# A change to a kernel

A Trainium2 kernel in Tile for eight cores. Each change is traced through the code before it is run; then its result is given, and at the end why.

## The inputs

From the reference program:

~~~python
D_MODEL = 1024
BATCH = 1
SEQ = 512
DEPTH = 2
GRID_W = 64
CTX_LEN = 256
HEAD_DIM = 64
N_Q_HEADS = 8
N_KV_HEADS = 2
Q_PER_KV = N_Q_HEADS // N_KV_HEADS
ATTN_WIDTH = N_Q_HEADS * HEAD_DIM
KV_WIDTH = N_KV_HEADS * HEAD_DIM
WINDOW = 128
BLOCK = 128
ROPE_BASE = 10000.0
POOL_WINDOWS = (2, 4, 8, 16)
POOL_GROUP = 64
POOL_WIDTH = POOL_GROUP * len(POOL_WINDOWS)
CONV_WIDTH = 256
CONV_K = 31
N_BRANCH = 3
SPLIT_POOL = POOL_WIDTH
SPLIT_Q = SPLIT_POOL + ATTN_WIDTH
SPLIT_K = SPLIT_Q + KV_WIDTH
SPLIT_V = SPLIT_K + KV_WIDTH
SPLIT_CONV = SPLIT_V + 2 * CONV_WIDTH
IN_WIDTH = SPLIT_CONV + N_BRANCH * D_MODEL
D_FF = 4 * D_MODEL
ALPHA = (2 * DEPTH) ** 0.25
BETA = (8 * DEPTH) ** -0.25
LN_EPS = 1e-5
NEG = -1e30
kernel_name = "hybrid_pool_swa_conformer_deepnorm_dit"
_drawn_inputs = setup_float32
def setup_float32(seed: int = 0) -> dict:
    key = jax.random.key(0)
    ks = jax.random.split(key, 32)
    f = jnp.float32
    D = D_MODEL
    def nrm(k, shape, s):
        return jax.random.normal(k, shape, f) * s
    return {
        "x": nrm(ks[0], (BATCH, SEQ, D), 1.0),
        "c": nrm(ks[1], (BATCH, D), 1.0),
        "ctx": nrm(ks[2], (BATCH, CTX_LEN, D), 1.0),
        "c_ctx": nrm(ks[3], (D,), 1.0),
        "w_mod": nrm(ks[4], (DEPTH, D, 6 * D), 0.5 * D ** -0.5),
        "b_mod": nrm(ks[5], (DEPTH, 6 * D), 0.02),
        "w_in": nrm(ks[6], (DEPTH, D, IN_WIDTH), D ** -0.5),
        "b_in": nrm(ks[7], (DEPTH, IN_WIDTH), 0.02),
        "pool_w": nrm(ks[8], (DEPTH, len(POOL_WINDOWS), POOL_GROUP, POOL_GROUP), POOL_GROUP ** -0.5),
        "pool_scale": 1.0 + nrm(ks[9], (DEPTH, POOL_WIDTH), 0.02),
        "w_pool_out": nrm(ks[10], (DEPTH, POOL_WIDTH, D), POOL_WIDTH ** -0.5),
        "attn_sink": nrm(ks[11], (DEPTH, N_Q_HEADS), 0.5),
        "w_attn_out": nrm(ks[12], (DEPTH, ATTN_WIDTH, D), ATTN_WIDTH ** -0.5),
        "conv_w": nrm(ks[13], (DEPTH, CONV_K, CONV_WIDTH), CONV_K ** -0.5),
        "conv_b": nrm(ks[14], (DEPTH, CONV_WIDTH), 0.02),
        "conv_ln_g": 1.0 + nrm(ks[15], (DEPTH, CONV_WIDTH), 0.02),
        "conv_ln_b": nrm(ks[16], (DEPTH, CONV_WIDTH), 0.02),
        "w_conv_out": nrm(ks[17], (DEPTH, CONV_WIDTH, D), CONV_WIDTH ** -0.5),
        "w_out": nrm(ks[18], (DEPTH, D, D), BETA * D ** -0.5),
        "ln1_g": 1.0 + nrm(ks[19], (DEPTH, D), 0.02),
        "ln1_b": nrm(ks[20], (DEPTH, D), 0.02),
        "w_mlp1": nrm(ks[21], (DEPTH, D, D_FF), D ** -0.5),
        "b_mlp1": nrm(ks[22], (DEPTH, D_FF), 0.02),
        "w_mlp2": nrm(ks[23], (DEPTH, D_FF, D), BETA * D_FF ** -0.5),
        "b_mlp2": nrm(ks[24], (DEPTH, D), 0.02),
        "ln2_g": 1.0 + nrm(ks[25], (DEPTH, D), 0.02),
        "ln2_b": nrm(ks[26], (DEPTH, D), 0.02),
    }
def setup_float32(seed=0):
    import zlib
    import numpy as np
    out = dict(_drawn_inputs(seed))
    spreads = {}
    factors = {'ctx': 8.0,
     'c_ctx': 4.197,
     'b_mod': 3.352,
     'b_in': 8.0,
     'pool_scale': 8.0,
     'attn_sink': 8.0,
     'w_attn_out': 2.76,
     'conv_b': 8.0,
     'conv_ln_g': 8.0,
     'conv_ln_b': 8.0,
     'b_mlp1': 8.0,
     'b_mlp2': 8.0}
    for name, (base, spread) in spreads.items():
        noise = np.random.default_rng([zlib.crc32(name.encode()), seed]).standard_normal(out[name].shape)
        drawn = base * np.exp(spread * noise) if base else spread * noise
        out[name] = __import__('jax').numpy.asarray(drawn.astype(out[name].dtype))
    for name, factor in factors.items():
        out[name] = (out[name] * factor).astype(out[name].dtype)
    return out
def setup_inputs():
    return {k: jnp.asarray(v).astype(jnp.bfloat16) for k, v in setup_float32(0).items()}
~~~

## The kernel

This version passes the check below. Parts that the changes do not touch are left out, as marked.

~~~python
import ml_dtypes
import numpy as np
from concourse import bass, mybir
BF = mybir.dt.bfloat16
F32 = mybir.dt.float32
AF = mybir.ActivationFunctionType
ALU = mybir.AluOpType
AX = mybir.AxisListType
RG = [list(range(8))]
ALPHA = 4.0 ** 0.25
EPS = 1e-5
NEG = -1e30
NG = 3
T = 256
f = 32
CTX = 2
NWARM = 6
def input_shard_spec():
    m = ("core_a", "core_b", "hbm")
    return {
        "w_mod": (None, m, None),
        "ctx": (None, m, None),
        "c": (None, m),
        "c_ctx": (m,),
        "w_mlp1": (None, None, m),
        "b_mlp1": (None, m),
        "w_mlp2": (None, m, None),
    }
def _tables():
    bf = ml_dtypes.bfloat16
    a = np.arange(128)
    ident = np.eye(128, dtype=np.float32)
    up = np.where(a[:, None] < a[None, :], NEG, 0.0).astype(np.float32)
    lo = np.where(a[:, None] > a[None, :], NEG, 0.0).astype(np.float32)
    swap = np.zeros((128, 128), np.float32)
    swap[a, a ^ 16] = 1.0
    mi = (a[:, None] % 64 == np.arange(64)[None, :]).astype(np.float32)
    gm = (a[:, None] // 32 == np.arange(4)[None, :]).astype(np.float32)
    cb = np.concatenate([ident, up, lo, swap, mi, gm], axis=1).astype(bf)
    t = np.arange(512)
    inv = 10000.0 ** (-np.arange(16, dtype=np.float64) / 16)
    d = np.arange(64)
    pos = np.where(d[:, None] < 32, (t // 64)[None, :], (t % 64)[None, :])
    ang = pos * inv[d % 16][:, None]
    sgn = np.where((d % 32) < 16, 1.0, -1.0)[:, None]
    cos = np.cos(ang)
    sin = np.sin(ang) * sgn
    rope = np.concatenate([np.concatenate([cos, cos], 0), np.concatenate([sin, sin], 0)], 1).astype(bf)
    icnt = np.zeros((8, 768), np.float32)
    taps = np.zeros((8, 2, 16), np.float32)
    for r in range(8):
        w = (2, 4, 8, 16)[r // 2]
        for off, L in ((0, 512), (512, 256)):
            tt = np.arange(L)
            lo_ = np.clip(tt - w // 2, 0, L)
            hi_ = np.clip(tt + w - w // 2, 0, L)
            icnt[r, off:off + L] = 1.0 / (hi_ - lo_)
        for s in range(15 - w // 2, 15 + w - w // 2):
            taps[r, s % 2, s // 2] = 1.0
    return cb, rope, icnt, taps.reshape(8, 32).astype(bf)
def v1(n):
    return .06 + n / 960
def v2(n):
    return .065 + n / 1920
def sc(n):
    return .095 + n / 1200
class Tok:
    __slots__ = ("t",)
    def __init__(self, t=0.0):
        self.t = t
class Ev:
    def __init__(self):
        self.tok = None
    def set(self, tok):
        self.tok = tok
TICK = 3.4133
T0 = 19.3
KINDS = ("qkv", "conv", "dwconv", "attn", "gates", "convnorm", "pool", "phase2", "mlp", "phase4")
PRIO = {}
# ... lines 80 to 93 left out
BIAS = 0.002
PRIO_X = {"modB": 21.9, "late": 29.1, "w0": 38.6, "w1": 30.6}
ORDER = [0, 1, 2]
LAT = {"PE": 0.2, "V": 0.14, "S": 0.16, "CD": 0.38, "D": 1.9, "P": 0.2}
class Sched:
    def __init__(self, banks):
        self.free_at = {"PE": 0.0, "V": 0.0, "S": 0.0, "D": 0.0, "P": 0.0}
        self.banks = [0.0] * banks
        self.threads = []
        self.n = 0
        self.cols = {}
        self.hot = {}
    def rate(self, i):
        if self.cols.get(i - 1, 0.0) < 3060:
            self.hot[i] = 0
            return 0.5
        self.hot[i] = self.hot.get(i - 1, 0) + 1
        return 1.0 if self.hot[i] == 1 else 0.8125
    def pe(self, t, work):
        while work > 1e-6:
            i = int(t / TICK + 1e-9)
            r = self.rate(i)
            w = min(work, ((i + 1) * TICK - t) * r)
            self.cols[i] = self.cols.get(i, 0.0) + w * 2200
            work -= w
            t = t + w / r + 1e-7
        return t
    def add(self, gen, prio):
        self.n += 1
        th = [prio, self.n, gen, None]
        self.threads.append(th)
        self.step(th, None)
    def step(self, th, val):
        try:
            th[3] = th[2].send(val)
        except StopIteration:
            th[3] = None
            self.threads.remove(th)
    def est(self, th):
        r = th[3]
        if isinstance(r, Ev):
            return None if r.tok is None else -1.0
        if r[0] == "ps":
            keep = 2 if th[2].__name__ in ("gates", "mlp") else 0
            if len(self.banks) <= keep:
# ... lines 139 to 149 left out
    def free(self, tok):
        self.banks.append(tok.t)
    def run(self):
        while self.threads:
# ... lines 154 to 172 left out
            r = th[3]
            if r[0] == "ps":
                self.banks.remove(min(self.banks))
                self.step(th, Tok(t))
            else:
                e, dur = r[0], r[1]
# ... lines 179 to 184 left out
                self.free_at["D" if e == "CD" else e] = end
                self.step(th, Tok(end + LAT[e]))
def kernel(tc, ins, outs):
    nc = tc.nc
# ... lines 189 to 192 left out
    icnt_d = nc.inline_tensor(icnt_np, name="tab_icnt")
    taps_d = nc.inline_tensor(taps_np, name="tab_taps")
    pid = nc.sync.partition_id()
    gpid = nc.gpsimd.partition_id()
    nc.scalar.preload_act_table_set("natural_log_exp_and_others")
    E = mybir.EngineType
    with tc.sbuf_pool(name="wp", bufs=1) as wp, tc.sbuf_pool(name="ap", bufs=1) as ap, \
            tc.sbuf_pool(name="tp", bufs=1) as tp, tc.psum_pool(name="pp", bufs=8) as pp:
        with tc.manual_schedule(engines={E.PE, E.DVE, E.Activation, E.SP}):
            _emit(tc, nc, ins, out, wp, ap, tp, pp, pid, gpid, cb_d, rope_d, icnt_d, taps_d)
def _emit(tc, nc, ins, out, wp, ap, tp, pp, pid, gpid, cb_d, rope_d, icnt_d, taps_d):
    V, S, PE, dma, gdma = nc.vector, nc.scalar, nc.tensor, nc.sync.dma_start, nc.gpsimd.dma_start
    sch = Sched(8)
    last_pe = [None]
    def mm(*a, **k):
        last_pe[0] = PE.matmul(*a, **k)
    def psum(dt=F32):
        n = 512 if dt == F32 else 1024
        t_ = pp.tile([128, n], dt, name="ps_f" if dt == F32 else "ps_b", tag="ps")
        return t_
    x = ins["x"][0]
    xt = ap.tile([96, 1024], BF, name="xt", tag="ff0")
    dma(out=xt[0:64, :], in_=x.rearrange("(g s) d -> g s d", g=2)[:, bass.ds(pid * 32, 32), :])
    sdma = S.dma_start
    c2 = wp.tile([2, 128], BF, name="c2")
    sdma(out=c2[0:1, :], in_=ins["c"][:, :])
    sdma(out=c2[1:2, :], in_=ins["c_ctx"][:].unsqueeze(0))
    sdma(out=xt[64:96, :], in_=ins["ctx"][0])
    cb = wp.tile([128, 580], BF, name="cb")
    sdma(out=cb[:, 0:128], in_=cb_d[:, 0:128])
# ... lines 223 to 225 left out
    def mod_pieces(l):
        t_ = wp.tile([128, 6144], BF, name=f"wmod{l}", tag="wmod")
        wmod[l] = t_
        src = ins["w_mod"][l]
        return [(lambda h=h: dma(out=t_[:, h * 1024:(h + 1) * 1024], in_=src[:, h * 1024:(h + 1) * 1024]), .79) for h in range(6)]
    def win_pieces(l):
        wi = wp.tile([128, 8, 672], BF, name=f"win{l}", tag="wmod" if l else "win0")
        win[l] = wi
        src = ins["w_in"][l].rearrange("(k p) c -> p k c", p=128)
        ps = [(0, 64, pid * 64 + 256, .73), (64, 64, (pid // 4) * 64 + 768, .73), (128, 64, (pid // 4) * 64 + 896, .73),
              (192, 32, pid * 32 + 1024, .45), (224, 32, pid * 32, .45), (256, 32, pid * 32 + 1280, .45)]
        r = [(lambda o=o, n=n, c=c: dma(out=wi[:, :, o:o + n], in_=src[:, :, bass.ds(c, n)]), d) for o, n, c, d in ps]
        for h in range(2):
            r.append((lambda h=h: dma(out=wi[:, h * 4:h * 4 + 4, 288:672], in_=src[:, h * 4:h * 4 + 4, bass.ds(pid * 384 + 1536, 384)]), 1.16))
        return r
    def wb_pieces(l):
        t_ = wp.tile([128, 8, 1024], BF, name=f"wb{l}", tag="wb")
        wb[l] = t_
        a = ins["w_attn_out"][l].rearrange("(r i p) n -> i r p n", i=4, p=16)
        c = ins["w_conv_out"][l].rearrange("(r i p) n -> i r p n", i=2, p=16)
        po = ins["w_pool_out"][l].rearrange("(k p) n -> p k n", p=128)
        r = [(lambda i=i: dma(out=t_[:, i, :], in_=a[i]), .79) for i in range(4)]
        r += [(lambda i=i: dma(out=t_[:, 4 + i, :], in_=c[i]), .79) for i in range(2)]
        r += [(lambda i=i: dma(out=t_[:, 6 + i, :], in_=po[:, i, :]), .79) for i in range(2)]
        return r
    def big_pieces(store, l, nm, src, K, n, step):
        t_ = wp.tile([128, K, n], BF, name=f"{nm}{l}", tag=nm)
        store[l] = t_
        s_ = src.rearrange("(k p) n -> p k n", p=128)
        return [(lambda h=h: dma(out=t_[:, h:h + step, :], in_=s_[:, h:h + step, :]), step * n * 256 / 334e3) for h in range(0, K, step)]
    win, wb, wo, w1, w2 = {}, {}, {}, {}, {}
    rA = wp.tile([32, 128], BF, name="rA")
    rB = wp.tile([105, 128], BF, name="rB")
    rM = wp.tile([96, 128], BF, name="rM")
    nc.gpsimd.memset(rA[:], 0.0)
    nc.gpsimd.memset(rB[96:105, :], 0.0)
    b = ins["b_in"]
    gdma(out=rM[:], in_=ins["b_mod"].rearrange("l (k p) -> (l k) p", p=128))
    gp4 = gpid // 4
    gdma(out=rA[18:20, 0:64], in_=b[:, bass.ds(gpid * 64 + 256, 64)])
    gdma(out=rA[18:20, 64:128], in_=b[:, bass.ds(gp4 * 64 + 768, 64)])
    gdma(out=rA[20:22, 0:32], in_=b[:, bass.ds(gpid * 32 + 1024, 32)])
    gdma(out=rA[20:22, 32:64], in_=b[:, bass.ds(gpid * 32, 32)])
    gdma(out=rA[24:26, 0:64], in_=b[:, bass.ds(gp4 * 64 + 896, 64)])
    skb = wp.tile([128, 2], BF, name="skb")
    taps = wp.tile([128, 2, 16], BF, name="taps")
    bd = wp.tile([128, 2, 2, 256], BF, name="bd")
    pw1 = wp.tile([128, 2, 2, 64], BF, name="pw1")
    def small_params(after):
        def gdma(**k):
            i_ = nc.gpsimd.dma_start(**k)
            tc.add_manual_dep(i_.ins, after.ins.name, mybir.DependencyInfo(mybir.DependencyClass.Sync, mybir.DependencyReason.DATA),
                              reason="after the first exchanges")
        gdma(out=rB[100:103, :], in_=b[1, bass.ds(gpid * 384 + 1536, 384)].rearrange("(k p) -> k p", p=128))
        gdma(out=rB[103:105, 64:96], in_=ins["conv_b"][:, bass.ds(gpid * 32, 32)])
        nc.gpsimd.memset(taps[:], 0.0)
        for s in range(2):
            for l in range(2):
                gdma(out=taps[s * 64:s * 64 + 32, l, 0:16 - s],
                     in_=ins["conv_w"][l][s:31:2, :].rearrange("t c -> c t")[bass.ds(gpid * 32, 32), :])
                if l == 0:
                    for l2 in range(2):
                        gdma(out=taps[s * 64 + 32:s * 64 + 64, l2, :],
                             in_=taps_d[bass.ds(gpid, 1), s * 16:(s + 1) * 16].to_broadcast([32, 16]))
        for l in range(2):
            gdma(out=skb[:, l:l + 1], in_=ins["attn_sink"][l][bass.ds(gpid, 1)].unsqueeze(0).to_broadcast([128, 1]))
        for q, nm in ((92, "conv_ln_g"), (96, "conv_ln_b")):
            for l in range(2):
                gdma(out=rB[q + 2 * l:q + 2 * l + 2, :].rearrange("i (r p) -> i r p", p=16),
                     in_=ins[nm][l].rearrange("(r i p) -> i r p", i=2, p=16))
        for l in range(2):
            for i in range(2):
                gdma(out=pw1[:, l, i, :], in_=ins["pool_w"][l].rearrange("g (h i q) d -> i (g h) q d", h=2, i=2)[i])
        for l in range(2):
            for i in range(2):
                nc.gpsimd.tensor_tensor(bd[:, l, i, :].rearrange("p (g d) -> p g d", g=4),
                                        pw1[:, l, i, :].unsqueeze(1).to_broadcast([128, 4, 64]),
                                        cb[:, 576:580].unsqueeze(2).to_broadcast([128, 4, 64]), op=ALU.mult)
    rope = wp.tile([128, 1024], BF, name="rope")
    icnt = wp.tile([128, 768], F32, name="icnt")
    mp0, wp0 = mod_pieces(0), win_pieces(0)
    for fn, _ in mp0[0:2] + wp0[0:6]:
        fn()
    cb_rest()
    for i, nm in enumerate(("ln1_g", "ln1_b", "ln2_g", "ln2_b", "b_mlp2")):
        dma(out=rB[i * 16:i * 16 + 16, :], in_=ins[nm].rearrange("l (k p) -> (l k) p", p=128))
    dma(out=rB[80:88, :], in_=ins["b_mlp1"].rearrange("l (k p) -> (l k) p", p=128))
    dma(out=rB[88:92, :], in_=ins["pool_scale"].rearrange("l (k p) -> (l k) p", p=128))
    loaded = {}
    def loader():
        misc = [(lambda: dma(out=rope[:], in_=rope_d[:]), .8),
                (lambda: dma(out=icnt[96:128, :], in_=icnt_d[bass.ds(pid, 1), :].to_broadcast([32, 768])), .3)]
        plan = [("m0", lambda: misc + wp0[6:] + mp0[2:], None), ("wb0", lambda: wb_pieces(0), None), ("wo0", lambda: big_pieces(wo, 0, "wo", ins["w_out"][0], 8, 1024, 2), None),
                ("w10", lambda: big_pieces(w1, 0, "w1", ins["w_mlp1"][0], 8, 512, 4), None),
                ("w20", lambda: big_pieces(w2, 0, "w2", ins["w_mlp2"][0], 4, 1024, 2), None),
                ("wm1", lambda: mod_pieces(1), "mod0c"),
                ("win1", lambda: win_pieces(1), "mod1"),
                ("wb1", lambda: wb_pieces(1), "p2done"),
                ("wo1", lambda: big_pieces(wo, 1, "wo", ins["w_out"][1], 8, 1024, 2), None),
                ("w11", lambda: big_pieces(w1, 1, "w1", ins["w_mlp1"][1], 8, 512, 4), "mlpdone"),
                ("w21", lambda: big_pieces(w2, 1, "w2", ins["w_mlp2"][1], 4, 1024, 2), None)]
        for nm, mk, gate in plan:
            if gate:
                yield evs[gate]
            for fn, d in mk():
                tok = yield ("D", d, [])
                i_ = fn()
                if last_pe[0] is not None:
                    tc.add_manual_dep(i_.ins, last_pe[0].ins.name,
                                      mybir.DependencyInfo(mybir.DependencyClass.Sync, mybir.DependencyReason.DATA),
                                      reason="pace the load")
            loaded[nm].set(tok)
    for nm in ("m0", "wb0", "wo0", "w10", "w20", "wm1", "win1", "wb1", "wo1", "w11", "w21"):
        loaded[nm] = Ev()
    evs = {k: Ev() for k in ("sk", "dg", "mod0", "mod0c", "mod1", "p2done", "mlpdone")}
    ones = wp.tile([128, 1], BF, name="ones")
    V.memset(ones[:], 1.0)
    onesD = wp.tile([128, 128], BF, name="onesD")
    V.memset(onesD[:], 1.0 / 1024)
    onesC = wp.tile([128, 128], BF, name="onesC")
    V.memset(onesC[:], 1.0 / 256)
    eps = wp.tile([128, 1], F32, name="eps")
    V.memset(eps[:], EPS)
    def bc(p8, k=8):
        return p8.unsqueeze(2).to_broadcast([128, k, f])
    def bm(pf, k=8):
        return pf.unsqueeze(1).to_broadcast([128, k, f])
    def k8(ps_):
        return ps_[:, 0:8 * f].rearrange("p (c t) -> p c t", t=f)
    cf = wp.tile([2, 128], F32, name="cf")
# ... lines 356 to 359 left out
    sc2 = wp.tile([2, 128], BF, name="sc2")
# ... lines 361 to 363 left out
    scT = wp.tile([128, 2], BF, name="scT")
    S.activation(scT[:], pst[:, 0:2], AF.Copy)
    pm0 = psum()
    def compute_mod(l, pm, c0, c1):
        for c in range(c0, c1):
            mm(pm[:, (c - c0) * 2:(c - c0) * 2 + 2], wmod[l][:, c * 128:(c + 1) * 128], scT[:], start=True, stop=True)
    def share_mod(l, pm, c0, c1):
        n = (c1 - c0) * 2
        mine = wp.tile([128, n], F32, name=f"mmine{l}{c0}")
        V.tensor_copy(mine[:], pm[:, 0:n])
        allm = ap.tile([128, 8, n], F32, name=f"mall{l}{c0}", tag=f"oam{l}{c0}")
        with tc.collective(replica_groups=RG, shared_outs=[allm[:]], sems=1, stream="mod") as cc:
            (rv,) = cc.sems
            inc = cc.remote_dma_broadcast_einops(allm[:], mine[:], remote_sem=rv, repeat="R p e -> S p R e")
            cc.wait_inc(rv, inc, acquire=[allm[:]])
        return allm
    def spread_mod(l, allm, c0, c1):
        v0, v1 = c0 // 8, c1 // 8
        m = mods[l]
        for t in range(2):
            V.tensor_reduce(m[:, t, v0:v1, :].rearrange("p v k -> p (v k)"),
                            allm[:].rearrange("p r (e t) -> p t e r", t=2)[:, t], axis=AX.X, op=ALU.add)
        V.tensor_tensor(m[:, :, v0:v1, :].rearrange("p t v k -> p t (v k)"), m[:, :, v0:v1, :].rearrange("p t v k -> p t (v k)"),
                        prM[:, l, c0:c1].unsqueeze(1).to_broadcast([128, 2, c1 - c0]), op=ALU.add)
    mods = {l: wp.tile([128, 2, 6, 8], F32, name=f"mod{l}") for l in range(2)}
    st = wp.tile([96, 2, 6], F32, name="st")
# ... lines 390 to 392 left out
    mv = wp.tile([96, 2], F32, name="mv")
    V.bn_aggr(mv[:], st[:])
    rs = wp.tile([96, 1], F32, name="rs")
    S.activation(rs[:], mv[:, 1:2], AF.Ln, bias=eps[0:96, :])
    S.activation(rs[:], rs[:], AF.Exp, scale=-0.5)
    allm0 = share_mod(0, pm0, 0, 16)
    gdma(out=rA[20:22, 64:96], in_=b[:, bass.ds(gpid * 32 + 1280, 32)])
    gdma(out=rA[12:15, :], in_=b[0, bass.ds(gpid * 384 + 1536, 384)].rearrange("(k p) -> k p", p=128))
    xn = ap.tile([96, 1024], BF, name="xn", tag="ff1")
    V.tensor_scalar(xn[:], xt[:], mv[:, 0:1], rs[:], op0=ALU.subtract, op1=ALU.mult)
# ... lines 403 to 413 left out
    for g in order:
        n_ = tp.tile([128, 8, f], BF, name="n0", tag=f"h{g}")
        src = pn[:, 0:768].rearrange("p (k t) -> p k t", t=96)[:, :, g * 32:(g + 1) * 32]
        if g == 0:
            S.activation(n_[:], src, AF.Copy)
        else:
            V.tensor_copy(n_[:], src)
        Hn[g] = ap.tile([128, 8, 8, f], BF, name=f"Hn{g}", tag=f"P{g}")
        with tc.collective(replica_groups=RG, shared_outs=[Hn[g][:]], sems=1, stream=f"g{g}") as cc:
            (rv,) = cc.sems
            inc = cc.remote_dma_broadcast_einops(
                Hn[g][:].rearrange("p r k f -> p r (k f)"), n_[:].rearrange("p k f -> p (k f)"),
                remote_sem=rv, repeat="R p e -> S p R e")
            cc.wait_inc(rv, inc, acquire=[Hn[g][:]])
    pwm = psum()
    ptm = psum(BF)
    PE.transpose(ptm[:, 0:96], rM[:], ident[0:96, 0:96])
    prM = wp.tile([128, 2, 48], F32, name="prM")
    V.tensor_copy(prM[:].rearrange("p l c -> p (l c)"), ptm[:, 0:96])
    for v in (1, 4):
        V.tensor_scalar(prM[:, :, v * 8:v * 8 + 8], prM[:, :, v * 8:v * 8 + 8], 1.0, None, op0=ALU.add)
    for k in range(8):
        PE.transpose(px[:, k * 96:(k + 1) * 96], xt[:, k * 128:(k + 1) * 128], ident[0:96, 0:96])
    for i in range(NWARM):
        PE.matmul(pwm[:], ident[0:96, :], xn[:, 0:512], start=True, stop=True)
    spread_mod(0, allm0, 0, 16)
    for g in order:
        X[g] = ap.tile([128, 8, f], BF, name=f"X{g}", tag=f"X{g}")
        V.tensor_copy(X[g][:], px[:, 0:768].rearrange("p (k t) -> p k t", t=96)[:, :, g * 32:(g + 1) * 32])
    pt = psum(BF)
    PE.transpose(pt[:, 0:32], rA[:], ident[0:32, 0:32])
    prA = wp.tile([128, 32], F32, name="prA")
    for t0 in sch.free_at:
        sch.free_at[t0] = T0
    gb = {}
    prm = {}
    prB = wp.tile([128, 105], F32, name="prB")
    sk = wp.tile([128, 2], F32, name="sk")
    dg = wp.tile([128, 2, 16, 64], BF, name="dg")
    def late_params():
        yield Ev0
        yield ("V", 0.2, [Tok(T0 + 9.5)])
        V.tensor_copy(sk[:], skb[:])
        evs["sk"].set(Tok(T0 + 9.5))
        for l in range(2):
            for hh in range(2):
                t = yield ("V", 0.6, [Tok(T0 + 9.5)])
                V.tensor_tensor(dg[:, l, hh * 8:hh * 8 + 8, :], mi.unsqueeze(1).to_broadcast([128, 8, 64]),
                                taps[:, l, hh * 8:hh * 8 + 8].unsqueeze(2).to_broadcast([128, 8, 64]), op=ALU.mult)
            if l == 0:
                evs["dg"].set(t)
                p = yield ("ps", "PE", [Tok(T0 + 12)])
                pB = psum(BF)
                yield ("PE", 0.1, [Tok(T0 + 12)])
                PE.transpose(pB[:, 0:105], rB[:], ident[0:105, 0:105])
                t = yield ("V", 0.2, [Tok(T0 + 12)])
                V.tensor_copy(prB[:], pB[:, 0:105])
                sch.free(t)
                evs["late"].set(t)
    Ev0 = Ev()
    evs["late"] = Ev()
    def gbias(l):
        t_ = wp.tile([128, 2, 8], F32, name=f"gb{l}")
        V.tensor_tensor(t_[:], mods[l][:, :, 5, :], prB[:, 64 + 8 * l:72 + 8 * l].unsqueeze(1).to_broadcast([128, 2, 8]), op=ALU.mult)
        gb[l] = t_
    def modB():
        yield loaded["m0"]
        for l, c0, c1, w_, e in ((0, 16, 48, "m0", "mod0"), (1, 0, 48, "wm1", "mod1")):
            tw = yield loaded[w_]
            p = yield ("ps", "PE", [tw])
            pm = psum()
            t = yield ("PE", .03 * (c1 - c0), [tw])
            compute_mod(l, pm, c0, c1)
            if l == 0:
                evs["mod0c"].set(t)
            t = yield ("V", 0.15, [t])
            allm = share_mod(l, pm, c0, c1)
            sch.free(t)
            t = yield ("CD", 1.1, [t])
            yield evs["late"]
            t = yield ("V", 1.2, [t])
            spread_mod(l, allm, c0, c1)
            gbias(l)
            evs[e].set(t)
    def layer_norm(u, k, on, tu, g):
        p = yield ("ps", "PE", [tu])
        pm = psum()
        t = yield ("PE", .027 * k, [tu], 1)
        for i in range(k):
            mm(pm[:, 0:f], on[:], u[:, i, :], start=(i == 0), stop=(i == k - 1))
        t = yield ("V", v1(k * f), [t])
        d = tp.tile([128, 8, f], BF, name="ln_d", tag=f"ln_d{g}")
        V.tensor_tensor(d[:, 0:k, :], u[:, 0:k, :], bm(pm[:, 0:f], k), op=ALU.subtract)
        sch.free(t)
        q = tp.tile([128, 8, f], BF, name="ln_q", tag=f"ln_q{g}")
        t = yield ("S", sc(k * f), [t])
        S.activation(q[:, 0:k, :], d[:, 0:k, :], AF.Square)
        p = yield ("ps", "PE", [t])
        pv = psum()
        t = yield ("PE", .027 * k, [t], 1)
# ... lines 514 to 516 left out
        r = tp.tile([128, f], F32, name="ln_r", tag=f"ln_r{g}")
# ... lines 518 to 520 left out
        rb = tp.tile([128, f], BF, name="ln_rb", tag=f"ln_rb{g}")
        S.activation(rb[:], r[:], AF.Exp, scale=-0.5)
        t = yield ("V", v2(k * f), [t])
        n = tp.tile([128, 8, f], BF, name="ln_n", tag=f"ln_q{g}")
# ... lines 525 to 527 left out
    def spread(l, which, tag, src, after):
        t = yield ("S", .31, after)
        w_ = wp.tile([128, 8, f], BF, name=f"w_{tag}{l}", tag=f"w_{tag}")
        S.activation(w_[:], bc(src), AF.Copy)
        wide[which] = (w_, t)
    def widen(l):
        tl = yield evs["late"]
        tm = yield evs["mod0"]
        if l:
            tm = yield evs["mod1"]
            yield evs["p4done"]
        m = mods[l]
        lcs = (0, 1) if l == 0 else (0,)
        for nm, c0 in (("l1g", 8 * l), ("l1b", 16 + 8 * l)):
            yield from spread(l, (l, nm), nm, prB[:, c0:c0 + 8], [tl])
        for lc in lcs:
            for nm, v in (("sc2", 4), ("sh2", 3)):
                yield from spread(l, (l, nm, lc), f"{nm}{lc}", m[:, lc, v, :], [tm])
        evs[f"wideA{l}"].set(wide[l, "sh2", lcs[-1]][1])
        for nm, c0 in (("l2g", 32 + 8 * l), ("l2b", 48 + 8 * l)):
            yield from spread(l, (l, nm), nm, prB[:, c0:c0 + 8], [tl])
        evs[f"wideB{l}"].set(wide[l, "l2b"][1])
        if l == 0:
            tm = yield evs["mod1"]
            for lc in lcs:
                for nm, v in (("sc1", 1), ("sh1", 0)):
                    yield from spread(l, (l, nm, lc), f"{nm}{lc}", mods[1][:, lc, v, :], [tm])
            evs["wideC"].set(wide[l, "sh1", 1][1])
    for k_ in ("wideA0", "wideB0", "wideA1", "wideB1", "wideC", "p4done"):
        evs[k_] = Ev()
    def affine(dst, n, a, b_, tn, g):
        t = yield ("V", v2(256), [tn])
        t_ = tp.tile([128, 8, f], BF, name="aff", tag=f"aff{g}")
        V.tensor_tensor(t_[:], n, wide[a][0][:], op=ALU.mult)
        t = yield ("V", v2(256), [t])
        V.tensor_tensor(dst, t_[:], wide[b_][0][:], op=ALU.add)
        return t
    def exchange(buf, src, stream, dur, tsrc, **pat):
        t = yield ("CD", dur, [Tok(tsrc.t + .38)])
        with tc.collective(replica_groups=RG, shared_outs=[buf[:]], sems=1, stream=stream) as cc:
            (rv,) = cc.sems
            d_ = pat.pop("dst", None)
            inc = cc.remote_dma_broadcast_einops(buf[:] if d_ is None else d_, src, remote_sem=rv, **pat)
            cc.wait_inc(rv, inc, acquire=[buf[:]])
        return t
    def gather_h(l, g, h, th):
        dst = ap.tile([128, 8, 8, f], BF, name=f"H{g}", tag=f"H{g}")
        t = yield from exchange(dst, h[:].rearrange("p k f -> p (k f)"), f"g{g}", 1.46, th,
                                dst=dst[:].rearrange("p r k f -> p r (k f)"), repeat="R p e -> S p R e")
        return dst, t
    def start_h(g):
        T1 = T0 + 1.46 * order.index(g)
        lc = 1 if g == CTX else 0
        m = mods[0]
        H[0, g] = ap.tile([128, 8, 8, f], BF, name=f"H{g}", tag=f"H{g}")
        tv = ts = Tok(T1)
        for k in range(8):
            if k == 4:
                HE[0, g].set(Tok(max(tv.t, ts.t)))
            if k % 3 != 2:
                tv = yield ("V", .256, [Tok(T1)])
                v_ = V.tensor_scalar(H[0, g][:, :, k, :], Hn[g][:, :, k, :], m[:, lc, 1, k:k + 1], m[:, lc, 0, k:k + 1], op0=ALU.mult, op1=ALU.add)
                if k == 0 and g == order[0]:
                    small_params(v_)
            else:
                ts = yield ("S", .49, [Tok(T1)])
                S.activation(H[0, g][:, :, k, :], Hn[g][:, :, k, :], AF.Identity, bias=m[:, lc, 0, k:k + 1], scale=m[:, lc, 1, k:k + 1])
        if g == order[0]:
            yield ("V", .1, [])
            V.tensor_copy(prA[:], pt[:, 0:32])
        HE2[0, g].set(Tok(max(tv.t, ts.t)))
        if g == order[-1]:
            Ev0.set(Tok(T0 + 6))
    sch.add(loader(), 1000)
    sch.add(late_params(), PRIO_X["late"])
# ... lines 603 to 608 left out
    def layer(l):
# ... lines 610 to 614 left out
        Q, K, VV, F_, G_, FT, GT, FA, FTA = {}, {}, {}, {}, {}, {}, {}, {}, {}
# ... lines 616 to 619 left out
        XL = ap.tile([128, 544], BF, name="XL", tag=f"XL{l}")
        XC = ap.tile([128, 288], BF, name="XC", tag="XC") if not last else None
        for t_, n in ((XL, 512), (XC, 256)):
            if t_ is not None:
                nc.gpsimd.memset(t_[:, 0:16], 0.0)
                nc.gpsimd.memset(t_[:, n + 14:n + 32], 0.0)
        for g in full:
            F_[g] = ap.tile([128, T], BF, name=f"F{g}", tag=f"F{g}")
            FA[g] = ap.tile([64, T], BF, name=f"FA{g}", tag=f"FA{g}")
        wdep = [loaded["win1"]] if last else []
        def qkv(g):
# ... lines 631 to 634 left out
            rhs = lambda k: H[l, g][:, :, k, :]
            p = yield ("ps", "PE", [tH])
            p1 = psum()
            for h in range(2):
                t = yield ("PE", .44, [(HE, HE2)[h][l, g]])
                for k in range(h * 4, h * 4 + 4):
                    mm(p1[:, 0:T], wi[:, k, 0:128], rhs(k), start=(k == 0), stop=(k == 7))
            p = yield ("ps", "PE", [tH])
            pv = psum()
            for h in range(2):
# ... lines 645 to 648 left out
            K[g] = ap.tile([64, T], BF, name=f"K{g}", tag=f"K{g}")
            Q[g] = ap.tile([64, T], BF, name=f"Q{g}", tag=f"Q{g}")
# ... lines 651 to 657 left out
            else:
                t1 = yield ("V", .395, [t])
                r1 = tp.tile([128, T], BF, name="rt1", tag=f"rt1{g}")
                V.scalar_tensor_tensor(r1[:], p1[:, 0:T], pqk, rope[:, g * T:g * T + T], op0=ALU.add, op1=ALU.mult)
                t2 = yield ("V", .395, [t])
                r2 = tp.tile([128, T], BF, name="rt2", tag=f"rt2{g}")
                V.scalar_tensor_tensor(r2[:], p1[:, 0:T], pqk, rope[:, 512 + g * T:512 + g * T + T], op0=ALU.add, op1=ALU.mult)
                sch.free(t2)
                p = yield ("ps", "PE", [t2])
                pq = psum()
                t = yield ("PE", .45, [t2])
# ... lines 669 to 674 left out
                V.tensor_scalar(Q[g][:], pq[0:64, 0:T], 0.125, None, op0=ALU.mult)
                t = Tok(max(t.t, t1.t))
                sch.free(t)
            tqk = t
            t = yield ("S", .3, [tv_])
            vT = tp.tile([128, T], BF, name="vT", tag=f"vT{g}")
            S.activation(vT[:], pv[:, 0:T], AF.Identity, bias=pvb)
            sch.free(t)
            p = yield ("ps", "PE", [t])
            pvt = psum()
            t = yield ("PE", .06, [t])
            for b_ in range(2):
                mm(pvt[:, b_ * 64:b_ * 64 + 64], vT[:, b_ * 128:b_ * 128 + 128], mi, start=True, stop=True)
            VV[g] = ap.tile([128, 2, 64], BF, name=f"V{g}", tag=f"V{g}")
            t = yield ("V", .2, [t])
            V.tensor_copy(VV[g][:].rearrange("p b d -> p (b d)"), pvt[:, 0:128])
            sch.free(t)
            ev["qkv", g].set(Tok(max(t.t, tqk.t)))
        def conv(g):
            tH = yield HE[l, g]
            for w_ in wdep:
                yield w_
            wi = win[l]
            p = yield ("ps", "PE", [tH])
            p2 = psum()
            for h in range(2):
# ... lines 701 to 705 left out
            sg = tp.tile([128, T], F32, name="sg", tag=f"sg{g}")
# ... lines 707 to 721 left out
            V.tensor_copy(xp[64:96, 14 + o:14 + o + T], xp[0:32, 15 + o:15 + o + T])
            ev["xp", g].set(t)
        def dwconv(g):
            parts = [(CTX, 0, 0, 512), (CTX, 128, 128, 640)] if g == CTX else [(0, 0, 0, 0), (1, T, 0, T)]
            W = 128 if g == CTX else T
            ts = []
            for g2 in ([CTX] if g == CTX else [0, 1]):
                ts.append((yield ev["xp", g2]))
            ts.append((yield evs["dg"]))
            tl_ = yield evs["late"]
            p = yield ("ps", "PE", ts)
            xp = XC if g == CTX else XL
            pc = psum()
# ... lines 735 to 741 left out
            for i, (g2, o, fo, io) in enumerate(parts):
                tw = yield ("V", v1(W), [tpe])
                pw = tp.tile([128, T], F32, name="pw", tag=f"sg{g2}")
                V.tensor_tensor(pw[96:128, 0:W], pc[i * 64 + 32:i * 64 + 64, 0:W], icnt[96:128, io:io + W], op=ALU.mult)
                tc_ = yield ("S", sc(W) + .05, [tpe, tl_])
                S.activation(F_[g2][64:96, fo:fo + W], pc[i * 64:i * 64 + 32, 0:W], AF.Identity, bias=pcb[64:96, :])
                tfr.append(Tok(max(tc_.t, tw.t)))
                t = yield ("V", v1(W), [tw])
                V.tensor_tensor(F_[g2][96:128, fo:fo + W], pw[96:128, 0:W], xp[96:128, 14 + o:14 + o + W], op=ALU.subtract)
                fin[g2] = Tok(max(t.t, tc_.t, fin[g2].t if g2 in fin else 0))
            for g2 in fin:
                ev["fc", g2].set(fin[g2])
            sch.free(Tok(max(x_.t for x_ in tfr)))
        def attn(g):
            ts = []
            for g2 in ([CTX] if g == CTX else [CTX, 0, 1]):
                ts.append((yield ev["qkv", g2]))
            ts.append((yield evs["sk"]))
            mx = tp.tile([128, 2, 3], F32, name="mx", tag=f"mx{g}")
            V.tensor_copy(mx[:], sk[:, l:l + 1].unsqueeze(2).to_broadcast([128, 2, 3]))
            ac = tp.tile([128, 2, 3], F32, name="ac", tag=f"ac{g}")
            V.memset(ac[:], 0.0)
            locs = [[] if g == CTX else [kb for kb in (n - 1, n, n + 1) if 0 <= kb < 4] for n in (2 * g, 2 * g + 1)]
            p = yield ("ps", "PE", ts)
            pc = psum()
            t = yield ("PE", .22, ts)
# ... lines 768 to 773 left out
            for b_ in range(2):
                loc, n = locs[b_], 2 * g + b_
                if not loc:
                    continue
                p = yield ("ps", "PE", ts)
                pl = pls_[b_] = psum()
                t = yield ("PE", .055 * (2 * len(loc) - 1), ts)
# ... lines 781 to 789 left out
            nm = tp.tile([128, 2], F32, name="nm", tag=f"nm{g}")
            Pr = tp.tile([128, 2, 640], BF, name="Pr", tag=f"Pr{g}")
            PT = tp.tile([128, 2, 640], BF, name="PT", tag=f"PT{g}")
            dn = tp.tile([128, 2], F32, name="dn", tag=f"dn{g}")
            dgn = tp.tile([128, 2, 128], BF, name="dgn", tag=f"dgn{g}")
            td = [None, None]
            for b_ in range(2):
# ... lines 797 to 808 left out
                t = yield ("S", .15, [tn])
                S.activation(ac[:, b_, 2:3], nm[:, b_:b_ + 1], AF.Exp, bias=sk[:, l:l + 1])
                td[b_] = t
            p = yield ("ps", "PE", td)
            po = psum()
            t = None
            for b_ in range(2):
# ... lines 816 to 823 left out
                for i0, i1 in ((0, 4), (4, nb)):
                    i1 = min(i1, nb)
                    if i1 <= i0:
                        continue
                    p = yield ("ps", "PE", [tg])
                    pt_ = psum()
                    t = yield ("PE", .055 * (i1 - i0), [tg])
# ... lines 831 to 839 left out
                    te.append(t)
                t = Tok(max(x_.t for x_ in te))
                td[b_] = t
            nbs = [2 + len(locs[b_]) for b_ in range(2)]
# ... lines 844 to 855 left out
            S.activation(FA[g][:, 128:256], po[64:128, 0:128], AF.Copy)
            t = Tok(max(t.t, t1.t))
            sch.free(t)
            ev["fa", g].set(t)
        def gates(g):
            tH = yield HE[l, g]
# ... lines 862 to 864 left out
            G_[g] = ap.tile([128, 3, T], BF, name=f"G{g}", tag=f"G{g}")
            for c in range(3):
                p = yield ("ps", "PE", [tH])
                pg = psum()
                for h in range(2):
# ... lines 870 to 873 left out
                e = tp.tile([128, T], F32, name="ge", tag=f"ge{c % 2}{g}")
# ... lines 875 to 882 left out
            GT[g] = ap.tile([128, 8, 3, f], BF, name=f"GT{g}", tag=f"GT{g}")
            t = yield from exchange(GT[g], G_[g][:], f"x{g}", .55, t, rearrange="R p c (S f) -> S p R c f")
            ev["gt", g].set(t)
        def feats(g):
            tb = yield ev["fc", g]
            FT[g] = ap.tile([128, 4, f], BF, name=f"FT{g}", tag=f"FT{g}")
            t = yield from exchange(FT[g], F_[g][64:128, :].rearrange("p (s f) -> p s f", f=f), f"c{g}", .1, tb,
                                    rearrange="R (i p) S f -> S (R p) i f", sizes={"p": 16})
            ev["ft", g].set(t)
        def featsa(g):
            ta = yield ev["fa", g]
            FTA[g] = ap.tile([128, 4, f], BF, name=f"FTA{g}", tag=f"FTA{g}")
            t = yield from exchange(FTA[g], FA[g][:].rearrange("p (s f) -> p s f", f=f), f"g{g}", .1, ta,
                                    rearrange="R (i p) S f -> S (R p) i f", sizes={"p": 16})
            ev["fta", g].set(t)
        cvs, pls = {}, {}
        def convnorm(g):
            tf = yield ev["ft", g]
            n, t = yield from layer_norm(FT[g][:, 0:2, :], 2, onesC, tf, g)
            z = tp.tile([128, 2, f], F32, name="z", tag=f"z{g}")
# ... lines 903 to 906 left out
            zc = tp.tile([128, 2, f], F32, name="zc", tag=f"zc{g}")
# ... lines 908 to 915 left out
            cv = tp.tile([128, 2, f], BF, name="cv", tag=f"cv{g}")
            V.tensor_tensor(cv[:], z[:], zc[:], op=ALU.mult)
            cvs[g] = cv
            ev["cv", g].set(t)
        def pool(g):
            tf = yield ev["ft", g]
            p = yield ("ps", "PE", [tf])
            pp_ = psum()
            t = yield ("PE", .15, [tf])
# ... lines 925 to 928 left out
            pl = tp.tile([128, 2, f], BF, name="pl", tag=f"pl{g}")
            V.tensor_tensor(pl[:], pp_[:, 0:2 * f].rearrange("p (e t) -> p e t", e=2),
                            prB[:, 88 + 2 * l:90 + 2 * l].unsqueeze(2).to_broadcast([128, 2, f]), op=ALU.mult)
            sch.free(t)
            pls[g] = pl
            ev["pl", g].set(t)
        H2 = {}
        def phase2(g):
            lc = 1 if g == CTX else 0
            m = mods[l]
            tg = yield ev["gt", g]
            yield evs[f"mod{l}"]
            yield evs[f"wideA{l}"]
            tw = yield loaded[f"wb{l}"]
            wbt = wb[l]
            gt = GT[g][:].rearrange("p r c f -> p (r c) f")
            xa = tp.tile([128, 8, f], BF, name="xa", tag=f"xa{g}")
# ... lines 946 to 948 left out
            for br, wk in ((0, (6, 7)), (2, (4, 5)), (1, (0, 1, 2, 3))):
# ... lines 950 to 955 left out
                if br == 1:
                    ts = yield ev["fta", g]
                    src = FTA[g]
                p = yield ("ps", "PE", [ts, tw])
                py = psum()
                t = yield ("PE", .0265 * 8 * len(wk), [ts, tw], 1)
# ... lines 962 to 966 left out
                y = tp.tile([128, 8, f], BF, name=f"y{br}", tag=f"y{br}{g}")
# ... lines 968 to 970 left out
                if len(ys) == 2:
                    t01 = yield ("V", .2, [t])
                    m01 = tp.tile([128, 8, f], BF, name="m01", tag=f"m01{g}")
                    V.tensor_tensor(m01[:], ys[0][:], ys[1][:], op=ALU.add)
            t = yield ("V", .2, [t])
            mm_ = tp.tile([128, 8, f], BF, name="mm", tag=f"mm{g}")
            V.tensor_tensor(mm_[:], m01[:], ys[2][:], op=ALU.add)
            two = yield loaded[f"wo{l}"]
            p = yield ("ps", "PE", [t, two])
            pw = psum()
            tin = t
# ... lines 982 to 986 left out
            u = tp.tile([128, 8, f], BF, name="u", tag=f"u{g}")
            ut = tp.tile([128, 8, f], BF, name="ut", tag=f"ge0{g}")
# ... lines 989 to 993 left out
            X[g] = ap.tile([128, 8, f], BF, name=f"X{g}", tag=f"X{g}")
            t = yield from affine(X[g][:], n1[:], (l, "l1g"), (l, "l1b"), t, g)
            n2, t = yield from layer_norm(X[g], 8, onesD, t, g)
            h = tp.tile([128, 8, f], BF, name="h", tag=f"h{g}")
            t = yield from affine(h[:], n2[:], (l, "sc2", lc), (l, "sh2", lc), t, g)
            H2[g], t = yield from gather_h(l, g, h, t)
            ev["h2", g].set(t)
            done["p2"] += 1
            if done["p2"] == 3:
                evs["p2done"].set(t)
        R8 = {}
        def mlp(g):
# ... lines 1006 to 1008 left out
            ff = ap.tile([128, 4, T], BF, name=f"ff{g}", tag=f"ff{g}")
            tfs = []
            pend = None
            def evac(c, p_, t):
                t = yield ("S", .36, [t])
                rl = tp.tile([128, T], BF, name="rl", tag=f"rl{c % 2}{g}")
                S.activation(rl[:], p_[:, 0:T], AF.Relu, bias=prB[:, 80 + 4 * l + c:81 + 4 * l + c])
                sch.free(t)
                t = yield ("V", .2, [t])
                V.tensor_tensor(ff[:, c, :], rl[:], rl[:], op=ALU.mult)
                tfs.append(t)
            for c in range(4):
                p = yield ("ps", "PE", [tH, tw1])
                p_ = psum()
                for h in range(2):
# ... lines 1024 to 1031 left out
            Pt = ap.tile([128, 8, 8, f], BF, name=f"P{g}", tag=f"P{g}")
# ... lines 1033 to 1048 left out
            for j in range(4):
                p = yield ("ps", "PE", tfs + [tw2])
                p_ = psum()
                for mm2 in range(2):
# ... lines 1053 to 1060 left out
            R8[g] = ap.tile([128, 8, 8, f], BF, name=f"R8{g}", tag=f"H{g}")
            t = yield from exchange(R8[g], Pt[:].rearrange("p s m t -> p s (m t)"), f"g{g}", 1.46, Tok(max(x_.t for x_ in tl)),
                                    dst=R8[g][:].rearrange("p r m t -> p r (m t)"), rearrange="R p S e -> S p R e")
            ev["r8", g].set(t)
            done["mlp"] += 1
            if done["mlp"] == 3:
                evs["mlpdone"].set(t)
        def phase4(g):
            lc = 1 if g == CTX else 0
# ... lines 1070 to 1072 left out
            xa = tp.tile([128, 8, f], BF, name="xa4", tag=f"xa4{g}")
            V.scalar_tensor_tensor(xa[:], X[g][:], ALPHA, bc(gb[l][:, lc, :]), op0=ALU.mult, op1=ALU.add)
            yield evs[f"wideB{l}"]
            tr = yield ev["r8", g]
            p = yield ("ps", "PE", [tr])
            p_ = psum()
            t = yield ("PE", .9, [tr])
# ... lines 1080 to 1082 left out
            u = tp.tile([128, 8, f], BF, name="u", tag=f"u{g}")
# ... lines 1084 to 1086 left out
            X[g] = ap.tile([128, 8, f], BF, name=f"X{g}", tag=f"X{g}")
            t = yield from affine(X[g][:], n1[:], (l, "l2g"), (l, "l2b"), t, g)
            if not last:
                tm = yield evs["wideC"]
                n2, t = yield from layer_norm(X[g], 8, onesD, t, g)
                h = tp.tile([128, 8, f], BF, name="h", tag=f"h{g}")
                t = yield from affine(h[:], n2[:], (l, "sc1", lc), (l, "sh1", lc), t, g)
                H[1, g], t = yield from gather_h(l, g, h, t)
                HE[1, g].set(t)
                done["p4"] += 1
                if done["p4"] == 3:
                    evs["p4done"].set(t)
            else:
                p = yield ("ps", "PE", [t])
                pt = psum(BF)
                t = yield ("PE", .5, [t])
# ... lines 1103 to 1106 left out
                o_ = tp.tile([128, 256], BF, name="o_", tag=f"m01{g}")
                V.tensor_copy(o_[:], pt[:, 0:256])
                sch.free(t)
                oa = ap.tile([128, 8, 256], BF, name=f"oa{g}", tag=f"P{g}")
# ... lines 1111 to 1115 left out
        def go(fn, i, g):
            k = fn.__name__
            sch.add(fn(g), PRIO[l, k, g])
# ... lines 1119 to 1129 left out
    def second():
        yield evs["mod1"]
        layer(1)
    sch.add(second(), 0)
    sch.run()
~~~

## The check

Each version is built for the chip and then run in the instruction-level simulator with its race detector on. The run must end, and the outputs must be finite and agree with the reference within bounds. A version can fail by a data race, a semaphore race, a deadlock, NaN or inf, wrong values, a read of memory that it has not written, or a refusal by the build. The simulator fills memory that was never written with NaN and refuses most reads of bytes that still belong to an earlier tile. Tile gives a tile its slot at its first write; tiles of one tag take their slots in the order in which the code first writes them, while other ready work may be reordered; a deadlock over slots is found when the kernel is built.

## Change 1, to the kernel above

~~~diff
--- before.py
+++ after.py
@@ -14,7 +14,7 @@
 T = 256
 f = 32
 CTX = 2
-NWARM = 6
+NWARM = 7
 def input_shard_spec():
     m = ("core_a", "core_b", "hbm")
     return {
@@ -276,23 +276,22 @@
             i_ = nc.gpsimd.dma_start(**k)
             tc.add_manual_dep(i_.ins, after.ins.name, mybir.DependencyInfo(mybir.DependencyClass.Sync, mybir.DependencyReason.DATA),
                               reason="after the first exchanges")
-        gdma(out=rB[100:103, :], in_=b[1, bass.ds(gpid * 384 + 1536, 384)].rearrange("(k p) -> k p", p=128))
-        gdma(out=rB[103:105, 64:96], in_=ins["conv_b"][:, bass.ds(gpid * 32, 32)])
-        nc.gpsimd.memset(taps[:], 0.0)
-        for s in range(2):
-            for l in range(2):
+        gdma(out=skb[:], in_=ins["attn_sink"][:, bass.ds(gpid, 1)].rearrange("l o -> o l").to_broadcast([128, 2]))
+        def conv_taps(l):
+            for s in range(2):
                 gdma(out=taps[s * 64:s * 64 + 32, l, 0:16 - s],
                      in_=ins["conv_w"][l][s:31:2, :].rearrange("t c -> c t")[bass.ds(gpid * 32, 32), :])
-                if l == 0:
-                    for l2 in range(2):
-                        gdma(out=taps[s * 64 + 32:s * 64 + 64, l2, :],
-                             in_=taps_d[bass.ds(gpid, 1), s * 16:(s + 1) * 16].to_broadcast([32, 16]))
-        for l in range(2):
-            gdma(out=skb[:, l:l + 1], in_=ins["attn_sink"][l][bass.ds(gpid, 1)].unsqueeze(0).to_broadcast([128, 1]))
+        conv_taps(0)
+        for s in range(2):
+            gdma(out=taps[s * 64 + 32:s * 64 + 64, :, :],
+                 in_=taps_d[bass.ds(gpid, 1), s * 16:(s + 1) * 16].unsqueeze(1).to_broadcast([32, 2, 16]))
+        gdma(out=rB[103:105, 64:96], in_=ins["conv_b"][:, bass.ds(gpid * 32, 32)])
         for q, nm in ((92, "conv_ln_g"), (96, "conv_ln_b")):
             for l in range(2):
                 gdma(out=rB[q + 2 * l:q + 2 * l + 2, :].rearrange("i (r p) -> i r p", p=16),
                      in_=ins[nm][l].rearrange("(r i p) -> i r p", i=2, p=16))
+        gdma(out=rB[100:103, :], in_=b[1, bass.ds(gpid * 384 + 1536, 384)].rearrange("(k p) -> k p", p=128))
+        conv_taps(1)
         for l in range(2):
             for i in range(2):
                 gdma(out=pw1[:, l, i, :], in_=ins["pool_w"][l].rearrange("g (h i q) d -> i (g h) q d", h=2, i=2)[i])
@@ -452,21 +451,21 @@
     dg = wp.tile([128, 2, 16, 64], BF, name="dg")
     def late_params():
         yield Ev0
-        yield ("V", 0.2, [Tok(T0 + 9.5)])
+        yield ("V", 0.2, [Tok(T0 + 6.5)])
         V.tensor_copy(sk[:], skb[:])
-        evs["sk"].set(Tok(T0 + 9.5))
+        evs["sk"].set(Tok(T0 + 6.5))
         for l in range(2):
             for hh in range(2):
-                t = yield ("V", 0.6, [Tok(T0 + 9.5)])
+                t = yield ("V", 0.6, [Tok(T0 + (19 if l else 9.8))])
                 V.tensor_tensor(dg[:, l, hh * 8:hh * 8 + 8, :], mi.unsqueeze(1).to_broadcast([128, 8, 64]),
                                 taps[:, l, hh * 8:hh * 8 + 8].unsqueeze(2).to_broadcast([128, 8, 64]), op=ALU.mult)
             if l == 0:
                 evs["dg"].set(t)
-                p = yield ("ps", "PE", [Tok(T0 + 12)])
+                p = yield ("ps", "PE", [Tok(T0 + 13.5)])
                 pB = psum(BF)
-                yield ("PE", 0.1, [Tok(T0 + 12)])
+                yield ("PE", 0.1, [Tok(T0 + 13.5)])
                 PE.transpose(pB[:, 0:105], rB[:], ident[0:105, 0:105])
-                t = yield ("V", 0.2, [Tok(T0 + 12)])
+                t = yield ("V", 0.2, [Tok(T0 + 13.5)])
                 V.tensor_copy(prB[:], pB[:, 0:105])
                 sch.free(t)
                 evs["late"].set(t)
~~~

### Trace

1. The diff, hunk by hunk.
   - `NWARM = 6` becomes 7: one more warm-up matmul into `pwm`, reading `ident` and `xn`.
   - `small_params`: the order of the Pool queue's DMAs changes.
     - `skb` is now filled by one DMA instead of two.
     - `conv_taps(l)` writes `taps`, with l=0 early and l=1 late.
     - The pool taps take one DMA per `s` with a broadcast middle dim.
     - The `rB` rows 100:103 and 103:105 move later.
     - The line `nc.gpsimd.memset(taps[:], 0.0)` is removed.
   - `late_params`: the time tokens change. `sk` goes 9.5 to 6.5, `dg` goes to 9.8 or 19, and the `rB` transpose goes 12 to 13.5.

2. NWARM. The loop `PE.matmul(pwm[:], ident[0:96, :], xn[:, 0:512], start=True, stop=True)` makes trips i=0..6.
   - Each trip writes [128, 512] fp32, which is 2048 bytes, one bank.
   - K is 96 on both operands.
   - Every trip starts its own group, so nothing accumulates across trips.
   - The neighbours on PE are the eight transposes into `px` before and the `rA` transpose into `pt` after, in other PSUM tiles.
   - The Trainium skill's PSUM page says matmul writes land in issue order, so trip 7 over trip 6 is ordered. This closes.

3. The `skb` load. `ins["attn_sink"]` is [2, 8].
   - `[:, bass.ds(gpid, 1)]` is [2, 1], the rearrange `"l o -> o l"` gives [1, 2], and the broadcast gives [128, 2] with partition step 0 in DRAM.
   - The destination `skb[:]` is [128, 2]. Element (p, l) receives `attn_sink[l, gpid]`, the same value as the two old column DMAs gave.
   - Only the source repeats; each destination element is named once.
   - There are 256 two-byte runs. With 128 partitions over 16 engines that is about 16 per engine, far from any descriptor limit.
   - Both dtypes are bfloat16, so there is no cast.

4. The pool taps. `taps_d` is [8, 32] bf16.
   - The slice for `s` is [1, 16]; after `unsqueeze(1)` it is [1, 1, 16], broadcast to [32, 2, 16].
   - The destination `taps[s*64+32:s*64+64, :, :]` is [32, 2, 16]. For s=0 it is partitions 32..63, for s=1 partitions 96..127.
   - Both layers and all 16 columns are written, equal to the old l2=0 and l2=1 copies. The shapes agree.

5. The conv taps, by hand. `taps` is [128, 2, 16], and `conv_w[l]` is [31, 256].
   - l=0, s=0: `s:31:2` gives rows 0, 2, ..., 30, which is 16 rows. The destination is `taps[0:32, 0, 0:16]`, all 16 columns.
   - l=0, s=1: rows 1, 3, ..., 29, which is 15 rows. The destination is `taps[64:96, 0, 0:15]`, columns 0..14.
   - l=1, s=0 and s=1: the same columns of `taps[:, 1, :]`.
   - Together with step 4 the written set is partitions 0..63 and 96..127 complete, and partitions 64..95 in columns 0..14.
   - Column 15 of partitions 64..95 is not in the set, for either layer.

6. Question: does something else write `taps[64:96, l, 15]`?
   - Before the change, `nc.gpsimd.memset(taps[:], 0.0)` came ahead of the DMAs and supplied the zero for the missing 32nd tap.
   - The diff removes that line, and no hunk adds it back or moves it.
   - The other printed Pool memsets cover `rA`, `rB[96:105]`, and the edges of `XL` and `XC`.
   - `taps` is allocated in `wp` under its own default tag with bufs=1, so no earlier tile leaves data in its slot.
   - The 32 partitions × 2 layers in column 15 therefore stay as the simulator filled them, with NaN.

7. Question: is that column read? In `late_params`, `taps[:, l, hh * 8:hh * 8 + 8]` is the second operand of the multiply into `dg`.
   - hh=0 reads columns 0..7, all written.
   - hh=1 reads columns 8..15 on all 128 partitions, so it includes `taps[64:96, 0, 15]`.
   - It multiplies by `mi.unsqueeze(1)`, a 0/1 pattern of 64 columns. NaN times 0 is NaN as well as NaN times 1, so `dg[64:96, 0, 15, 0:64]` becomes NaN across all 64 columns.
   - For l=1 the same happens in `dg[64:96, 1, 15, :]`.
   - No gate skips this: `late_params` runs once `Ev0` is set at the end of `start_h`, on all cores alike.

8. Where it goes. `dwconv` waits for `evs["dg"]` and fills `pc`, which it reads into `F_` and `pw`. Its matmul lines are left out. If the 16th tap slot is contracted over all 128 partitions, a whole set of columns of `pc` turns NaN, then `F_`, the conv and pool features, and the output. The NaN in `dg` arises already at the Vector multiply, whatever those lines do.

9. The reordered `rB` writes. `rB[96:105, :]` has its early memset, and rows 103:105 in columns 64:96 and rows 100:103 are still written by Pool DMAs.
   - The transpose reads `rB[:]` in `late_params`, which runs after `small_params` has been traced, since `small_params(v_)` is called at k=0 of `start_h(order[0])` and `Ev0` is set by the last `start_h`.
   - So the read follows all the writes in trace order, and Tile places the waits.
   - The memset of `rB` before the DMAs is untouched. Rows 92:100 are written by the `conv_ln_g`/`conv_ln_b` loops as before.

10. The tokens 6.5, 9.8, 19 and 13.5 steer only the Python scheduler.
    - They change the order in which Vector and PE work is issued.
    - `evs["dg"].set(t)` is set at l==0 with layer 0 only, as before. The layer-1 `dg` multiplies now come later, and layer 1's `dwconv` is behind `second()`, which yields `evs["mod1"]`. `modB` reaches that only after `evs["late"]`.
    - Question: can layer 1's `dwconv` be emitted before the l=1 `dg` multiplies at T0+19? Layer 1 needs its `xp`, built from H[1], long after both phases of layer 0, while the T0+19 Vector work is high in the plan. The lines of `run` are left out, so this is not fully settled, but it would come later than step 7 in any case.

11. Deadlock through `skb`, `taps` and the PE transpose: each Pool DMA has a manual dependency on `v_`, the first Vector multiply of `start_h`, which needs only `Hn` and `mods[0]`. None of these waits on `small_params`. No cycle appears.

12. Weighing. One fault is certain on every schedule: column 15 of partitions 64..95 in `taps` has lost its only writer and is read by the hh=1 multiply. The simulator does not refuse such bytes but supplies NaN, so the forecast is NaN in `dg` on the way, rather than a refused read; a report naming the unwritten read itself is the nearest alternative. The ordering question in step 10 is only possible and would be met later.

Verdict before the run: it produces NaN or inf (chance of passing: 3 in 100).

### Result

The version read memory that it had not written, or went out of bounds.

~~~text
concourse.bass_interp.WorkerFailure: Worker process crashed during simulation: 1 (exit code 1), 2 (exit code 1), 4 (exit code 1), 5 (exit code 1), 6 (exit code 1), 8 (exit code 1)
Worker 1 raised RuntimeError: Attempt to read data for sbuf tensor taps_133 (id: 13) accessed memory that's partially uninitialized
(The other workers' errors are in this exception's `raised`, and on stderr.)
~~~

## Trying a fix

Steps 5 to 7 already found this fault: `taps_133` in the message is the tile `taps`, and its uninitialized part is column 15 of partitions 64..95 in both layers, read by the hh=1 multiply into `dg`. The simulator refused the partly written read before any NaN could spread.

~~~diff
--- before.py
+++ after.py
@@ -282,4 +282,5 @@
                 gdma(out=taps[s * 64:s * 64 + 32, l, 0:16 - s],
                      in_=ins["conv_w"][l][s:31:2, :].rearrange("t c -> c t")[bass.ds(gpid * 32, 32), :])
+        nc.gpsimd.memset(taps[:], 0.0)
         conv_taps(0)
         for s in range(2):
~~~

The memset again writes zero over the whole of `taps` before the first tap DMA, so column 15 of partitions 64..95 holds the zero of the absent 32nd tap in both layers, and Tile orders the later DMAs behind it. The new load order, the merged `skb` and pool tap copies and the time tokens stay. The remaining risk is in them: a broadcast shape, or an order of work that the left-out scheduler lines turn into a deadlock. Chance of passing: 88 in 100.

The patched version passed the check.

The run confirms that the gap in `taps` was the only fault that this check finds; the patched version was not run on a chip. The patch cures the fault by restoring the one removed line and gives up none of the new load order. A memset ahead of the `skb` load would serve as well. The merged copies, the time tokens and `NWARM = 7` passed only together; none was tested alone.

## Why change 1 failed

The rule, from the result of the run, is that this check stops a Vector read of a range that is only partly written. Before the change, the memset ahead of the loads covered what they leave out.

On a chip (not run) the multiply would take whatever the bytes held, and `dg` would carry a stray weight where `mi` is 1. The dwconv matmuls are left out, so the reach to the output is likely, not shown.

The trace in hindsight. The forecast missed the kind of failure, though its cause was right: steps 5 and 6 decided it.

Step 12 is false at "The simulator does not refuse such bytes but supplies NaN": the run raised an error at the read. Steps 7 and 8 share this: "becomes NaN" and "The NaN in `dg` arises already at the Vector multiply" describe a result that the refused read never produced.

Step 8's path onward and step 10's doubt rested on left-out lines. The patched version keeps the same DMAs, order and time tokens and passes, which settles the doubt of step 10 and bears out steps 9 and 11, for the simulator only.

To carry over. When a change removes a memset ahead of partial loads, add up the regions that the loads write and compare them with each later read's full range; a Vector read that takes in part of an unwritten remainder is itself refused by this check, before any NaN can spread.
